# A change to a kernel

A Trainium2 kernel in Tile. Each change is traced through the code before it is run; then its result is given, and at the end why.

## The inputs

From the reference program:

~~~python
D_MODEL = 2048
BATCH = 1
SEQ = 256
DEPTH = 2
N_EVEN = (DEPTH + 1) // 2
N_ODD = DEPTH // 2
A_HEAD_DIM = 64
A_HEADS = D_MODEL // 128
A_KV_HEADS = A_HEADS // 8
A_WIDTH = A_HEADS * A_HEAD_DIM
A_KV_WIDTH = A_KV_HEADS * A_HEAD_DIM
WINDOW = 128
A_BLOCK = 128
ROPE_THETA = 10000.0
B_HEAD_DIM = 128
B_HEADS = (D_MODEL // 2) // B_HEAD_DIM
B_WIDTH = B_HEADS * B_HEAD_DIM
B_CHUNK = 16
LB_FLOOR = 1e-30
C_HEAD_DIM = 128
C_HEADS = D_MODEL // C_HEAD_DIM
C_WIDTH = C_HEADS * C_HEAD_DIM
C_BLOCK = 128
EVEN_SPLITS = [A_WIDTH, A_KV_WIDTH, A_KV_WIDTH, A_WIDTH, B_WIDTH, B_WIDTH, B_WIDTH, B_WIDTH]
EVEN_IN = sum(EVEN_SPLITS)
EVEN_MIX = A_WIDTH + B_WIDTH
ODD_IN = 4 * C_WIDTH
EPS = 1e-6
HEAD_DIM = 128
N_HEADS = D_MODEL // HEAD_DIM
BRANCH_WIDTH = N_HEADS * HEAD_DIM
DSWA_PATTERNS = ((128, 1), (512, 4), (2048, 16))
N_GROUPS = 3
DSWA_QBLOCK = 128
MOBA_BLOCK = 256
MOBA_TOPK = 3
MOBA_QCHUNK = 16
N_MIXERS = 2
N_A = (DEPTH + 1) // 2
N_B = DEPTH // 2
NEG = -1e30
def setup_inputs(seed=0):
    out = dict(first_inputs(seed))
    for name, value in second_inputs(seed + 1).items():
        if name != "x":
            out[name + "_2"] = value
    return out
def setup_inputs(seed=0):
    import zlib
    import numpy as np
    out = dict(_drawn_inputs(seed))
    spreads = {}
    factors = {'ln_even': 4.323,
     'q_norm_a': 8.0,
     'k_norm_a': 8.0,
     'sinks_a': 8.0,
     'g_norm_b': 6.285,
     'ln_odd': 5.235,
     'norm_w_2': 8.0,
     'mod_b_2': 5.685,
     'final_norm_w_2': 2.843}
    for name, (base, spread) in spreads.items():
        noise = np.random.default_rng([zlib.crc32(name.encode()), seed]).standard_normal(out[name].shape)
        drawn = base * np.exp(spread * noise) if base else spread * noise
        out[name] = __import__('jax').numpy.asarray(drawn.astype(out[name].dtype))
    for name, factor in factors.items():
        out[name] = (out[name] * factor).astype(out[name].dtype)
    return out
~~~

## The kernel

This version passes the check below. Parts that the changes do not touch are left out, as marked.

~~~python
from collections import deque
from contextlib import ExitStack
import numpy as np
import concourse.bass as bass
import concourse.tile as tile
from concourse import mybir
from concourse._compat import with_exitstack
F32 = mybir.dt.float32
F32R = mybir.dt.float32r
I32 = mybir.dt.int32
AF = mybir.ActivationFunctionType
ALU = mybir.AluOpType
AX = mybir.AxisListType
D = 2048
NT = 256
NKC = 16
EPS = 1e-6
NEG = -1e30
RAW_B, HI_B, LO_B = 4, 5, 4
PAGE_B, T2_B = 9, 10
C_ID, C_ONE, C_NONE, C_NU, C_LT, C_LE, C_LET, C_GTT, C_COS, C_SIN = (
    0, 128, 256, 384, 512, 640, 768, 896, 1024, 1088)
C_W = 1152
L_W = 1536
def _consts():
    i = np.arange(128)
    cp = np.zeros((128, C_W), np.float32)
    cp[:, C_ID:C_ID + 128] = np.eye(128)
    cp[:, C_ONE:C_ONE + 128] = 1.0
    cp[:, C_NONE:C_NONE + 128] = -1.0
    cp[:, C_NU:C_NU + 128] = -(i[:, None] > i[None, :]).astype(np.float32)
    cp[:, C_LT:C_LT + 128] = i[:, None] < i[None, :]
    cp[:, C_LE:C_LE + 128] = i[None, :] <= i[:, None]
    cp[:, C_LET:C_LET + 128] = i[:, None] <= i[None, :]
    cp[:, C_GTT:C_GTT + 128] = i[:, None] > i[None, :]
    half = 32
    inv = (1.0 / (np.float32(10000.0) ** (np.arange(half, dtype=np.float32) / np.float32(half))))
    ang = np.arange(NT, dtype=np.float32)[:, None] * inv.astype(np.float32)[None, :]
    cos = np.cos(ang).astype(np.float32).reshape(2, 128, half).transpose(1, 0, 2)
    sin = np.sin(ang).astype(np.float32).reshape(2, 128, half).transpose(1, 0, 2)
    cp[:, C_COS:C_COS + 64] = cos.reshape(128, 64)
    cp[:, C_SIN:C_SIN + 64] = sin.reshape(128, 64)
    ce = np.zeros((128, L_W), np.float32)
    for l in range(7):
        m = 1 << l
        same = (i[:, None] // (2 * m)) == (i[None, :] // (2 * m))
# ... lines 47 to 50 left out
    dist = t[:, None] - t[None, :]
    for g, ok in enumerate([(dist >= 0) & (dist <= 128), (dist >= 0) & (dist % 4 == 0),
                            (dist >= 0) & (dist % 16 == 0), dist >= 0]):
        dm = np.where(ok, dist, 1e33).astype(np.float32)
        cd[:, g * 384:g * 384 + 128] = dm[:128, :128]
        cd[:, g * 384 + 128:g * 384 + 384] = dm[128:, :]
    return cp, ce, cd
class Act:
    def __init__(self):
        self.hi = [None] * 4
        self.lo = [None] * 4
class Chunk:
    def __init__(self, w, c0, n, mode="x", bm=False, done=None, done_b=None, kind="in"):
        self.w, self.c0, self.n, self.mode, self.bm = w, c0, n, mode, bm
        self.done, self.done_b, self.kind = done, done_b, kind
        self.ps = None
        self.pieces = []
        self.started = set()
class Raw:
    def __init__(self, kind, src, k, n):
        self.kind, self.src, self.k, self.n = kind, src, k, n
        self.t = None
        self.left = 0
class Piece:
    def __init__(self, raw, k0, nk, n, kc0):
        self.raw, self.k0, self.nk, self.n, self.kc0 = raw, k0, nk, n, kc0
        self.hi = self.lo = None
class ModUnit:
    def __init__(self, raw, part, col, kg, j):
        self.raw, self.part, self.col, self.kg, self.j = raw, part, col, kg, j
@with_exitstack
def two_stacks_kernel(ctx: ExitStack, tc: tile.TileContext, A, out, layers="EODM"):
    nc = tc.nc
    V, S, G, PE = nc.vector, nc.scalar, nc.gpsimd, nc.tensor
    P = lambda **k: ctx.enter_context(tc.tile_pool(**k))
    p_c = P(name="c", bufs=1)
    p_act = P(name="act", bufs=12)
    p_raw = P(name="raw", bufs=RAW_B)
    p_hi = P(name="whi", bufs=HI_B)
    p_lo = P(name="wlo", bufs=LO_B)
    p_pg = P(name="pg", bufs=PAGE_B)
    p_t2 = P(name="t2", bufs=T2_B)
    p_sm = P(name="sm", bufs=40)
    p_ps = P(name="ps", bufs=2, space=bass.MemoryType.PSUM)
    p_pb = P(name="pb", bufs=4, space=bass.MemoryType.PSUM)
    p_dr = P(name="dr", bufs=1, space=bass.MemoryType.DRAM)
    def page(n="pg"):
        return p_pg.tile([128, 1024], F32, tag="pg", name=n)
    def t2(n="t2"):
        return p_t2.tile([128, 512], F32, tag="t2", name=n)
    def sm(n="sm"):
        return p_sm.tile([128, 16], F32, tag="sm", name=n)
    def bank(n="bk"):
        return p_pb.tile([128, 512], F32, tag="b", name=n)
    def act32r(n):
        return p_act.tile([128, 4, 256], F32R, tag="a", name=n)
    def mm(o, l, r, start=True, stop=True, **k):
        PE.matmul(o, l, r, start=start, stop=stop, skip_group_check=True, **k)
    def tr(o, i):
        PE.transpose(o, i, ident)
    def act(o, i, f, **k):
        S.activation(o, i, f, **k)
    def tt(o, a, b, op):
        V.tensor_tensor(o, a, b, op=op)
    def ts(o, a, s1, s2, op0, op1=None):
        if op1 is None:
            V.tensor_scalar(o, a, s1, None, op0=op0)
        else:
            V.tensor_scalar(o, a, s1, s2, op0=op0, op1=op1)
    def stt(o, a, s, b, op0, op1):
        V.scalar_tensor_tensor(o, a, s, b, op0=op0, op1=op1)
    MUL, ADD, SUB, MAX, MIN = ALU.mult, ALU.add, ALU.subtract, ALU.max, ALU.min
    x = p_c.tile([128, 2, D], F32, name="x")
    cp = p_c.tile([128, C_W], F32, name="cp")
    mh = p_c.tile([128, 16], F32, name="mh")
    cs = p_c.tile([128, 16], F32, name="cs")
    x1 = p_c.tile([1, 128], F32, name="x1")
    ident = cp[:, C_ID:C_ID + 128]
    ones = cp[:, C_ONE:C_ONE + 128]
    pri, bg = deque(), deque()
    width = [2]
    def adv(g):
        try:
            next(g)
            return True
        except StopIteration:
            return False
    def pump(npri=1):
        for _ in range(npri):
            if pri and not adv(pri[0]):
                pri.popleft()
        for g in list(bg)[:width[0]]:
            if not adv(g):
                bg.remove(g)
    def flush_pri():
        while pri:
            if not adv(pri[0]):
                pri.popleft()
    def flush_until(cond, what):
        n = 0
        while not cond():
            pump()
            n += 1
            assert n < 4000, what
# ... lines 155 to 159 left out
    def dma_ahead(most=RAW_B):
        while raws and live_raw[0] < most:
            r = raws.popleft()
            r.t = p_raw.tile([128, 2048], F32, tag="r", name="raw")
            nc.sync.dma_start(r.t.rearrange("p (k n) -> p k n", n=r.n), r.src)
            live_raw[0] += 1
    def raw_done(r):
        r.left -= 1
        if r.left == 0:
            live_raw[0] -= 1
    def split_hi():
        while hi_ptr and n_hi[0] < HI_B and hi_ptr[0].raw.t is not None:
            p = hi_ptr.popleft()
            p.hi = p_hi.tile([128, 1024], F32R, tag="h", name="whi")
            act(p.hi, p.raw.t[:, p.k0 * p.n:(p.k0 + p.nk) * p.n], AF.Copy)
            n_hi[0] += 1
    def split_lo(maxmod=2):
        nm = 0
        while units:
            u = units[0]
            if u.raw.t is None:
                return
            if isinstance(u, ModUnit):
                if nm >= maxmod:
                    return
                nm += 1
                mod_unit(u)
            else:
                if n_lo[0] >= LO_B or u.hi is None:
                    return
                u.lo = p_lo.tile([128, 1024], F32R, tag="l", name="wlo")
                V.tensor_sub(u.lo, u.raw.t[:, u.k0 * u.n:(u.k0 + u.nk) * u.n], u.hi.bitcast(F32))
                n_lo[0] += 1
            units.popleft()
            raw_done(u.raw)
            dma_ahead()
    def ahead():
        split_hi()
        split_lo()
        dma_ahead()
        split_hi()
    def release(p):
        p.hi = p.lo = None
        n_hi[0] -= 1
        n_lo[0] -= 1
# ... lines 205 to 207 left out
    def mod_unit(u):
        key = (u.part, u.col)
        src = u.raw.t[:, u.j * 512:(u.j + 1) * 512]
        kc = u.kg * 4 + u.j
        if kc == 0:
            mod_acc[key] = t2("macc")
            ts(mod_acc[key], src, cs[:, 0:1], None, MUL)
        else:
            stt(mod_acc[key], src, cs[:, kc:kc + 1], mod_acc[key], MUL, ADD)
        if kc == NKC - 1:
            bg.appendleft(mod_fin(key))
    def mod_fin(key):
# ... lines 220 to 226 left out
        bk = bank("mb")
# ... lines 228 to 231 left out
        if col == 3:
# ... lines 233 to 243 left out
            dr = p_dr.tile([D], F32, name=f"mod{i}{p}")
            G.dma_start(dr.rearrange("(a b) -> a b", b=128), r[0:16, 0:128])
            mod_row[part] = dr
    def mod_units(parts):
# ... lines 248 to 258 left out
        return us
    def silu_gen(ps, dst, after=None):
        a = dst
        act(a, ps, AF.Abs)
        yield
        act(a, a, AF.Exp, scale=-1.0)
        yield
        act(a, a, AF.Ln, bias=1.0)
        yield
        stt(a, ps, 0.0, a, MIN, SUB)
        yield
        act(a, a, AF.Exp)
        yield
        tt(a, a, ps, MUL)
        if after is not None:
            after()
    def silu2_gen(ps, dst):
        act(dst, ps, AF.Tanh, scale=0.5)
        yield
        stt(dst, dst, 1.0, ps, ADD, MUL)
    class Norm:
        def __init__(self, s_src, sh_src=None):
            self.s_src, self.sh_src = s_src, sh_src
            self.ss = None
            self.xs = [None] * 4
            self.sb = {}
            self.idx = [0, 0]
            self.h = {}
            self.r = {}
            self.sh = None
            self.ht = Act()
        def prefetch(self, c0, n):
            t = t2("sb")
            G.dma_start(t[:, 0:n], self.s_src()[c0:c0 + n].partition_broadcast(128))
            self.sb[c0] = t
        def load_shift(self):
            if self.sh_src is not None:
                self.sh = [page("sh"), page("sh")]
                for k in range(2):
                    G.dma_start(self.sh[k], self.sh_src()[k * 1024:(k + 1) * 1024].partition_broadcast(128))
        def chunk(self, c0, n, bs, last=True):
# ... lines 300 to 303 left out
            if self.xs[q] is None:
                self.xs[q] = p_act.tile([128, 2, 512], F32, tag="a", name="xs")
# ... lines 306 to 312 left out
            if len(bs) == 2:
                tt(self.xs[q][:, :, o:o + n], x[:, :, c0:c0 + n],
                   sb[:, None, 0:n].to_broadcast([128, 2, n]), MUL)
            else:
                b = bs[0]
                tt(self.xs[q][:, b, o:o + n], x[:, b, c0:c0 + n], sb[:, 0:n], MUL)
        def rstd(self, b):
            r = sm("rstd")
            V.tensor_reduce(r[:, 0:1], self.ss[:, b * 8:b * 8 + 8], axis=AX.X, op=ADD)
            ts(r[:, 0:1], r[:, 0:1], 1.0 / D, EPS, MUL, ADD)
            G.tensor_tensor(r[:, 1:2], r[:, 0:1], mh[:, 0:1], op=ALU.pow)
            self.r[b] = r[:, 1:2]
        def hq(self, b):
            self.h[b] = [page("h"), page("h")]
            for q in range(4):
                o = self.h[b][q // 2][:, (q % 2) * 512:(q % 2) * 512 + 512]
                if self.sh is not None:
                    stt(o, self.xs[q][:, b, :], self.r[b],
                        self.sh[q // 2][:, (q % 2) * 512:(q % 2) * 512 + 512], MUL, ADD)
                else:
                    ts(o, self.xs[q][:, b, :], self.r[b], None, MUL)
        def T(self, b, q, ht):
            if ht.hi[q] is None:
                ht.hi[q] = act32r("hhi")
                ht.lo[q] = act32r("hlo")
            src = self.h[b][q // 2]
            bk = bank("hT")
            for j in range(4):
                c = (q % 2) * 512 + j * 128
                tr(bk[:, j * 128:(j + 1) * 128], src[:, c:c + 128])
            bv = bk.rearrange("p (k t) -> p k t", k=4)
            hi = ht.hi[q][:, :, b * 128:(b + 1) * 128]
            act(hi, bv, AF.Copy)
            V.tensor_sub(ht.lo[q][:, :, b * 128:(b + 1) * 128], bv, hi.bitcast(F32))
    yt = [Act()]
    def yT_gen(pg, q, gate=None):
        Y = yt[0]
# ... lines 350 to 352 left out
        yield
        yv = pg.rearrange("p (b f) -> p b f", b=2)
        Y.hi[q] = hi = act32r("yhi")
        lo = act32r("ylo")
        for k2 in range(2):
            bk = bank("yT")
            for k in range(2):
                for b in range(2):
                    kc = k2 * 2 + k
                    tr(bk[:, (k * 2 + b) * 128:(k * 2 + b + 1) * 128], yv[:, b, kc * 128:(kc + 1) * 128])
            bv = bk.rearrange("p (k t) -> p k t", k=2)
            act(hi[:, k2 * 2:k2 * 2 + 2, :], bv, AF.Copy)
            V.tensor_sub(lo[:, k2 * 2:k2 * 2 + 2, :], bv, hi[:, k2 * 2:k2 * 2 + 2, :].bitcast(F32))
            yield
        Y.lo[q] = lo
    def v3(ps):
        return ps.rearrange("p (b f) -> p b f", b=2)
    def ev_T(ps, scale, dst):
        t = page("qk")
        act(t, ps, AF.Copy, scale=scale)
        tv = t.rearrange("p (b f) -> p b f", b=2)
        yield
        o = page("qkT")
        for k2 in range(2):
            bk = bank("qkT")
            for k in range(2):
                for b in range(2):
                    hh = k2 * 2 + k
                    tr(bk[:, (k * 2 + b) * 128:(k * 2 + b + 1) * 128], tv[:, b, hh * 128:(hh + 1) * 128])
            if k2 == 0:
                act(o[:, 0:512], bk, AF.Copy)
            else:
                V.tensor_copy(o[:, 512:1024], bk)
            yield
        dst.append(o.rearrange("p (h t) -> p h t", h=4))
    def ev_copy(ps, dst):
        t = page("v")
        act(t, ps, AF.Copy)
        dst.append(t.rearrange("p (b f) -> p b f", b=2))
        yield
    def ev_silu(ps, dst):
        t = page("sg")
        yield from silu_gen(ps, t)
        dst.append(t.rearrange("p (b f) -> p b f", b=2))
    def ev_silu2(ps, dst):
        t = page("sg")
        yield from silu2_gen(ps, t)
        dst.append(t.rearrange("p (b f) -> p b f", b=2))
    def layer_E():
        cl = p_c.tile([128, L_W], F32, tag="cl", name="cl")
        nc.sync.dma_start(cl, A["const_e"])
        W = A["w_in_even"][0]
        tb = p_pg.tile([128, 1024], F32, tag="pg", name="ropetab")
        ms = p_t2.tile([128, 512], F32, tag="t2", name="emisc")
        gn = ms[:, 0:128]
        qw, kw = ms[:, 128:192], ms[:, 192:256]
# ... lines 409 to 420 left out
        G.dma_start(lbt, A["lower_bounds"][0].rearrange("(h p) -> p h", p=128))
        cos = cp[:, C_COS:C_COS + 64].rearrange("p (b f) -> p b f", b=2)
        sin = cp[:, C_SIN:C_SIN + 64].rearrange("p (b f) -> p b f", b=2)
        tabs = []
        def prepare():
            for k, (w, sc) in enumerate([(qw, 0.125), (kw, 1.0)]):
                Ct = tb[:, k * 256:k * 256 + 128].rearrange("p (b f) -> p b f", b=2)
                St = tb[:, k * 256 + 128:k * 256 + 256].rearrange("p (b f) -> p b f", b=2)
                w1 = w[:, None, 0:32].to_broadcast([128, 2, 32])
                w2 = w[:, None, 32:64].to_broadcast([128, 2, 32])
                stt(Ct[:, :, 0:32], cos, sc, w1, MUL, MUL)
                stt(Ct[:, :, 32:64], cos, sc, w2, MUL, MUL)
                stt(St[:, :, 0:32], sin, -sc, w2, MUL, MUL)
                stt(St[:, :, 32:64], sin, sc, w1, MUL, MUL)
                tabs.append((Ct, St))
            tt(lb, lbt, lbt, SUB)
# ... lines 437 to 439 left out
            tt(lb, lb, lb, SUB)
            ts(col1, lb, -1.0, 1.0, MUL, ADD)
            ts(colA, lb, 1e-30, None, MAX)
            tt(colk, lb, colA, SUB)
            act(colC, col1, AF.Ln)
            act(colA, colA, AF.Ln, scale=float(2.0 ** 60))
            ts(colA, colA, float(60 * np.log(2.0)), None, SUB)
            tt(colCA, colC, colA, SUB)
        st = {}
        def rope(src, H, tab, outp):
            Ct, St = tab
            n = H * 64
            s4 = src.rearrange("p b (h d) -> p b h d", d=64)
            sq = page("sq")
            sv = sq[:, 0:2 * n].rearrange("p (b n) -> p b n", b=2)
            act(sv, src, AF.Square)
            yield
            r = sm("rq")
# ... lines 458 to 516 left out
        def ev_g(ps, c):
            t = page("ag")
            yield from silu_gen(ps, t)
            while st["ny", c] < 4:
                yield
            y = st.pop(("y", c)).rearrange("p b f -> p (b f)")
            tt(y, y, t, MUL)
            bg.appendleft(yT_gen(y, c, gate=late))
# ... lines 525 to 607 left out
        def ev_bq(ps, hf):
            t = page("bq")
            yield from silu_gen(ps, t)
            st["bq", hf] = t
            bg.append(levels(hf))
        def ev_bi(ps, hf):
            t = page("bi")
            act(t, ps, AF.Copy)
            st["bi", hf] = t.rearrange("p (b f) -> p b f", b=2)
            yield
        def ev_bg(ps, hf):
            t = page("bg")
            yield from silu_gen(ps, t)
            t4 = t.rearrange("p (g d) -> p g d", d=128)
            tt(t4, t4, gn[:, None, :].to_broadcast([128, 8, 128]), MUL)
            st["bg", hf] = t.rearrange("p (b f) -> p b f", b=2)
        def levels(hf):
# ... lines 625 to 639 left out
            def expo(l):
                m = 1 << l
                E = page("E")
                act(vw(E, m)[:, :, 1, :], vw(Pp, m)[:, :, 1, :], AF.Exp)
                act(vw(E, m)[:, :, 0, :], vw(Sp, m)[:, :, 0, :], AF.Exp)
                return E
            def factors(l, E):
                m = 1 << l
                vE, vP, vS = vw(E, m), vw(Pp, m), vw(Sp, m)
                if l < 7:
                    nb = 512 // m
                    tt(vS[:, :, 0, :], vS[:, :, 0, :], vP[:, :, 1, m - 1:m].to_broadcast([128, nb, m]), ADD)
                    tt(vP[:, :, 1, :], vP[:, :, 1, :], vP[:, :, 0, m - 1:m].to_broadcast([128, nb, m]), ADD)
                tt(vE[:, :, 1, :], vE[:, :, 1, :], vw(q, m)[:, :, 1, :], MUL)
                tt(vE[:, :, 0, :], vE[:, :, 0, :], vw(k, m)[:, :, 0, :], MUL)
# ... lines 655 to 670 left out
            E = expo(0)
# ... lines 672 to 674 left out
            for l in range(1, 8):
# ... lines 676 to 679 left out
                E = En
                yield
            del En
            yield
            products(7, E)
            del E, Sp, Pp, q, k
            while ("bi", hf) not in st:
                yield
# ... lines 688 to 690 left out
            for b in range(2):
                bk = bank("oB")
                for h in range(4):
                    w = slice(h * 128, (h + 1) * 128)
                    mm(bk[:, w], Ad[b][:, w], v[:, b, w], stop=(b == 0))
                    if b == 1:
                        mm(bk[:, w], Ax[:, w], v[:, 0, w], start=False)
                o = t2("oB")
                act(o, bk, AF.Copy)
                os_.append(o)
            yield
            r = sm("rB")
            for b in range(2):
                sq = t2("sqB")
                act(sq, os_[b], AF.Square)
                V.tensor_reduce(r[:, b * 4:b * 4 + 4], h4(sq), axis=AX.X, op=ADD)
            ts(r[:, 0:8], r[:, 0:8], 1.0 / 128, EPS, MUL, ADD)
            r2 = sm("rB2")
            G.tensor_tensor(r2[:, 0:8], r[:, 0:8], mh[:, 0:8], op=ALU.pow)
            while ("bg", hf) not in st:
                yield
            yield
            sg = st.pop(("bg", hf))
            y = page("yb")
            yv = y.rearrange("p (b f) -> p b f", b=2)
            for b in range(2):
                tt(h4(os_[b]), h4(os_[b]), r2[:, b * 4:b * 4 + 4, None].to_broadcast([128, 4, 128]), MUL)
                tt(yv[:, b, :], os_[b], sg[:, b, :], MUL)
            bg.appendleft(yT_gen(y, 2 + hf, gate=None))
            yield
        ch = []
        c = lambda c0, n, f, mode="x", bm=False: ch.append(Chunk(W, c0, n, mode, bm, done=f))
        c(1024, 256, lambda ps: pri.append(ev_kv(ps)), bm=True)
        for k in range(2):
            c(3328 + 512 * k, 512, lambda ps, k=k: pri.append(ev_f(ps, k)), "w")
            c(2304 + 512 * k, 512, lambda ps, k=k: pri.append(ev_bq(ps, k)), "w")
            c(4352 + 512 * k, 512, lambda ps, k=k: pri.append(ev_bi(ps, k)))
            c(5376 + 512 * k, 512, lambda ps, k=k: pri.append(ev_bg(ps, k)))
        for k in range(2):
            c(512 * k, 512, lambda ps, k=k: pri.append(ev_q(ps, k)))
        for k in range(2):
            c(1280 + 512 * k, 512, lambda ps, k=k: pri.append(ev_g(ps, k)))
        return ch, None
    def layer_O():
        W = A["w_in_odd"][0]
        def head(st, h):
            qT, kT, v, sg, y = st["q"][0], st["k"][0], st["v"][0], st["g"], st["y"]
            z = bank("z")
            mm(z[:, 0:256], kT[:, h, 0:128], qT[:, h, :])
            mm(z[:, 256:384], kT[:, h, 128:256], qT[:, h, 128:256])
            a = t2("oa")[:, 0:384]
            z = z[:, 0:384]
            act(a, z, AF.Abs)
            act(a, a, AF.Exp, scale=-1.0)
            act(a, a, AF.Ln, bias=1.0)
            yield
            nl = t2("onl")[:, 0:384]
            ls = t2("ols")[:, 0:384]
            stt(nl, z, 0.0, a, MAX, ADD)
            stt(ls, z, 0.0, a, MIN, SUB)
            dg = lambda t: t.rearrange("p (a b) -> p a b", b=128)[:, 0:3:2, :]
            lt = cp[:, None, C_LT:C_LT + 128].to_broadcast([128, 2, 128])
            tt(dg(nl), dg(nl), lt, MUL)
            yield
            yield
            rc = bank("rc")
            nu, no = cp[:, C_NU:C_NU + 128], cp[:, C_NONE:C_NONE + 128]
            mm(rc[:, 0:256], nu, nl[:, 0:256], stop=False)
            mm(rc[:, 128:256], no, nl[:, 256:384], start=False)
            mm(rc[:, 256:384], nu, nl[:, 256:384], start=False)
            tt(ls, ls, rc[:, 0:384], ADD)
            act(ls, ls, AF.Exp)
            yield
            tt(dg(ls), dg(ls), lt, MUL)
            yield
            yield
            while not st["g"]:
                yield
            o = bank("oO")
            vh = lambda b: v[:, b, h * 128:(h + 1) * 128]
            mm(o[:, 0:128], ls[:, 0:128], vh(0))
            mm(o[:, 128:256], ls[:, 128:256], vh(0), stop=False)
            mm(o[:, 128:256], ls[:, 256:384], vh(1), start=False)
            tt(y[:, :, h * 128:(h + 1) * 128], o[:, 0:256].rearrange("p (b f) -> p b f", b=2),
               st["g"][0][:, :, h * 128:(h + 1) * 128], MUL)
            st["n"] += 1
            if st["n"] == 4:
                bg.appendleft(yT_gen(st["yp"], st["i"], gate=late if st["i"] >= 2 else None))
                st.clear()
            yield
        def start(st):
            st["yp"] = page("yO")
            st["y"] = st["yp"].rearrange("p (b f) -> p b f", b=2)
            for h in range(4):
                bg.append(head(st, h))
        def then(gen, f):
            yield from gen
            f()
        ch = []
        for g in range(4):
            st = {"q": [], "k": [], "v": [], "g": [], "n": 0, "i": g}
            add512(ch, W, g * 512, g == 0,
                   lambda ps, st=st: pri.append(ev_T(ps, 128.0 ** -0.5, st["q"])))
            add512(ch, W, 2048 + g * 512, False, lambda ps, st=st: pri.append(ev_T(ps, 1.0, st["k"])))
            add512(ch, W, 4096 + g * 512, False,
                   lambda ps, st=st: pri.append(then(ev_copy(ps, st["v"]), lambda: start(st))))
            add512(ch, W, 6144 + g * 512, False, lambda ps, st=st: pri.append(ev_silu(ps, st["g"])))
        return ch, None
    def add512(ch, W, c0, first, f):
        if not first:
            ch.append(Chunk(W, c0, 512, "x", False, done=f))
            return
        ch.append(Chunk(W, c0, 256, "x", True, done=lambda ps: None))
        a = ch[-1]
        ch.append(Chunk(W, c0 + 256, 256, "x", False, done=f))
        ch[-1].join = a
    def layer_DM(which):
        W = A["a_w_in_2"][0] if which == "D" else A["b_w_in_2"][0]
        NG = 3 if which == "D" else 1
        cl_h = []
        def setup():
            if which == "D" or "D" not in layers:
                t = p_c.tile([128, L_W], F32, tag="cl", name="cld")
                nc.sync.dma_start(t, A["const_d"])
                cl_h.append(t)
                dm_const[:] = [t]
            else:
                cl_h.append(dm_const[0])
        def head(st, tri, g, h):
            hg = st["i"] * 4 + h
            slope = float(2.0 ** (-8.0 * (hg + 1) / 16))
            qT, kT, v = tri["q"][0], tri["k"][0], tri["v"][0]
            dm = cl_h[0][:, (g if which == "D" else 3) * 384:(g if which == "D" else 3) * 384 + 384]
            sp = bank("s")
            mm(sp[:, 0:128], qT[:, h, 0:128], kT[:, h, 0:128])
            mm(sp[:, 128:384], qT[:, h, 128:256], kT[:, h, :])
            s = t2("sD")
            stt(s[:, 0:384], dm, -slope, sp[:, 0:384], MUL, ADD)
            yield
            m = sm("mD")
            V.tensor_reduce(m[:, 0:1], s[:, 0:128], axis=AX.X, op=MAX, negate=True)
            V.tensor_reduce(m[:, 1:2], s[:, 128:384], axis=AX.X, op=MAX, negate=True)
            if g > 0:
                mo = st["m", h]
                tt(m[:, 0:2], m[:, 0:2], mo[:, 0:2], MIN)
                tt(m[:, 4:6], m[:, 0:2], mo[:, 0:2], SUB)
                act(m[:, 4:6], m[:, 4:6], AF.Exp)
            act(s[:, 0:128], s[:, 0:128], AF.Exp, bias=m[:, 0:1], accum_out=m[:, 2:3])
            act(s[:, 128:384], s[:, 128:384], AF.Exp, bias=m[:, 1:2], accum_out=m[:, 3:4])
            yield
            yield
            if g > 0:
                tt(mo[:, 2:4], mo[:, 2:4], m[:, 4:6], MUL)
                tt(m[:, 2:4], m[:, 2:4], mo[:, 2:4], ADD)
            pb = bank("pT")
            for k in range(3):
                tr(pb[:, k * 128:(k + 1) * 128], s[:, k * 128:(k + 1) * 128])
            pT = t2("pTD")
            act(pT[:, 0:384], pb[:, 0:384], AF.Copy)
            yield
            yield
            last = g == NG - 1
            if last:
                while not st["z"]:
                    yield
            o = bank("oD")
            vh = lambda b: v[:, b, h * 128:(h + 1) * 128]
            mm(o[:, 0:128], pT[:, 0:128], vh(0))
            mm(o[:, 128:256], pT[:, 128:256], vh(0), stop=False)
            mm(o[:, 128:256], pT[:, 256:384], vh(1), start=False)
            orun = st["o"][:, :, h * 128:(h + 1) * 128]
            ov = o[:, 0:256].rearrange("p (b f) -> p b f", b=2)
            if last:
                ts(m[:, 6:8], m[:, 2:4], 2.0, None, MUL)
                V.reciprocal(m[:, 8:10], m[:, 6:8])
            if g == 0 and not last:
                act(orun, ov, AF.Copy)
            elif g > 0:
                for b in range(2):
                    stt(orun[:, b, :], orun[:, b, :], m[:, 4 + b:5 + b], ov[:, b, :], MUL, ADD)
            if last:
                src = ov if NG == 1 else orun
                for b in range(2):
                    stt(orun[:, b, :], src[:, b, :], m[:, 8 + b:9 + b],
                        st["z"][0][:, b, h * 128:(h + 1) * 128], MUL, MUL)
                st["n"] += 1
                if st["n"] == 4:
                    bg.appendleft(yT_gen(st["yp"], st["i"], gate=late if st["i"] >= 2 else None))
                    st.clear()
            else:
                st["m", h] = m
            tri["n"] += 1
            if tri["n"] == 4:
                tri.clear()
            yield
        def start(st, tri, g):
            if g == 0:
                st["yp"] = page("yD")
                st["o"] = st["yp"].rearrange("p (b f) -> p b f", b=2)
            for h in range(4):
                bg.append(head(st, tri, g, h))
        def then(gen, f):
            yield from gen
            f()
        ch = []
        for i in range(4):
            st = {"z": [], "n": 0, "i": i}
            for g in range(NG):
                tri = {"q": [], "k": [], "v": [], "n": 0}
                b0 = g * 3 * D + i * 512
                add512(ch, W, b0, i == 0 and g == 0,
                       lambda ps, tri=tri: pri.append(ev_T(ps, 128.0 ** -0.5, tri["q"])))
                add512(ch, W, b0 + D, False, lambda ps, tri=tri: pri.append(ev_T(ps, 1.0, tri["k"])))
                add512(ch, W, b0 + 2 * D, False,
                       lambda ps, tri=tri, st=st, g=g: pri.append(
                           then(ev_copy(ps, tri["v"]), lambda: start(st, tri, g))))
            add512(ch, W, 3 * NG * D + i * 512, False, lambda ps, st=st: pri.append(ev_silu2(ps, st["z"])))
        return ch, setup
    dm_const = []
    late_flag = [False]
    def late():
        return late_flag[0]
    def out_chunks(w, gate, nxt):
        ch = []
        for c0, n in ((0, 512), (512, 512), (1024, 512), (1536, 256), (1792, 256)):
            bm = c0 == 1792
            def evac(ps, bs, c0=c0, n=n, bm=bm):
                pv = v3(ps)[:, :, 0:n]
                gb = gates.pop(c0) if gate is not None and bs[-1] == 1 else gates.get(c0)
                if gate is not None:
                    if len(bs) == 2:
                        tmp = page("gx").rearrange("p (b f) -> p b f", b=2)[:, :, 0:n]
                        tt(tmp, pv, gb[:, None, 0:n].to_broadcast([128, 2, n]), MUL)
                        yield
                        tt(x[:, :, c0:c0 + n], x[:, :, c0:c0 + n], tmp, ADD)
                    else:
                        b = bs[0]
                        tmp = t2("gx")[:, 0:n]
                        tt(tmp, pv[:, b, :], gb[:, 0:n], MUL)
                        tt(x[:, b, c0:c0 + n], x[:, b, c0:c0 + n], tmp, ADD)
                else:
                    if len(bs) == 2:
                        tt(x[:, :, c0:c0 + n], x[:, :, c0:c0 + n], pv, ADD)
                    else:
                        b = bs[0]
                        tt(x[:, b, c0:c0 + n], x[:, b, c0:c0 + n], pv[:, b, :], ADD)
                if not bm:
                    yield
                nxt.chunk(c0, n, bs)
                if bm:
                    nxt.rstd(bs[0])
                    if final[0]:
                        store(nxt, bs[0])
                    else:
                        nxt.hq(bs[0])
            k = Chunk(w, c0, n, "x", bm, kind="out")
            k.evac = evac
            if bm:
                def done_b(ps, b, evac=evac):
                    flush_pri()
                    for _ in evac(ps, [b]):
                        pass
                k.done_b = done_b
                k.done = lambda ps: None
            else:
                k.done = lambda ps, evac=evac: pri.append(evac(ps, [0, 1]))
            ch.append(k)
# ... lines 958 to 960 left out
    def store(nn, b):
        ov = out[0].rearrange("(b p) f -> p b f", p=128)
        for q in range(4):
            o = t2("fo")
            ts(o, nn.xs[q][:, b, :], nn.r[b], None, MUL)
            nc.sync.dma_start(ov[:, b, q * 512:(q + 1) * 512], o)
    korder = {"E": (2, 3, 0, 1), "O": (0, 1, 2, 3), "D": (0, 1, 2, 3), "M": (0, 1, 2, 3)}
    def make_pieces(c, order=(0, 1, 2, 3)):
        wv = c.w.rearrange("(k p) n -> p k n", p=128)
        rk = 4 if c.n == 512 else 8
        starts = [q * 4 for q in order] if rk == 4 else [order[0] // 2 * 8, order[2] // 2 * 8]
        for r0 in starts:
            r = Raw("w", wv[:, r0:r0 + rk, c.c0:c.c0 + c.n], rk, c.n)
            r.left = 2
            for j in range(2):
                c.pieces.append(Piece(r, j * rk // 2, rk // 2, c.n, r0 + j * rk // 2))
        c.k_first, c.k_last = c.pieces[0].kc0, c.pieces[-1].kc0 + c.pieces[-1].nk - 1
        return c.pieces
# ... lines 979 to 990 left out
    with tc.manual_schedule():
# ... lines 992 to 994 left out
        def load_x(b):
            for k in range(2):
                nc.sync.dma_start(x[:, b, k * 1024:(k + 1) * 1024], xv[:, b, k * 1024:(k + 1) * 1024])
        plans = []
        norms = [norm_of[l]() for l in layers] + [norm_of["F"]()]
        for li, l in enumerate(layers):
            ch, setup = lay[l]()
            oc = out_chunks(w_out[l], gate_of[l], norms[li + 1])
            ws = []
            for c in ch:
                ws += make_pieces(c)
            mu = mod_units(mods[l]) if set(layers) & set("DM") else []
            seq, k = [], 0
            span = max(1, len(ws) - 16)
            for j, p in enumerate(ws):
                seq.append(p)
                while k < len(mu) and 16 + k * (span - 16) / len(mu) <= j:
# ... lines 1012 to 1026 left out
        def silu_c():
            G.dma_start(cs, A["c_2"][0].rearrange("(p k) -> p k", k=16))
            yield
            e1, e2 = sm("c1"), sm("c2")
            act(e1, cs, AF.Abs)
            act(e1, e1, AF.Exp, scale=-1.0)
            act(e1, e1, AF.Ln, bias=1.0)
            yield
            stt(e2, cs, 0.0, e1, MIN, SUB)
            act(e2, e2, AF.Exp)
            yield
            tt(cs, cs, e2, MUL)
        norm = norms[0]
        lnr = [page("lnr"), page("lnr")]
        for k in range(2):
            S.dma_start(lnr[k][0:1, :], norm.s_src()[k * 1024:(k + 1) * 1024].unsqueeze(0))
        load_x(0)
        nc.sync.dma_start(cp, A["const_p"])
        dma_ahead(1)
        load_x(1)
        dma_ahead()
        V.memset(x1, 1.0)
        for q in range(4):
            norm.sb[q * 512] = bk = bank("lnb")
            mm(bk, x1, lnr[q // 2][0:1, (q % 2) * 512:(q % 2) * 512 + 512])
        for b in range(2):
            for c0 in range(0, D, 512):
                norm.chunk(c0, 512, [b])
            norm.rstd(b)
            norm.hq(b)
            if b == 0:
                split_hi()
                split_lo()
        norm.sb.clear()
        del lnr
        def mm_step(c, p, bs, act_, kcs=None):
            flush_until(lambda: (split_hi(), split_lo(), dma_ahead(), p.lo is not None)[-1], "split")
            if c.ps is None:
                while len(pri) > 1 and getattr(c, "join", None) is None:
                    pump()
                c.ps = c.join.ps if getattr(c, "join", None) is not None else \
                    p_ps.tile([128, 1024], F32, tag="m", name="ps")
                c.off = 256 if getattr(c, "join", None) is not None else 0
            hi = p.hi.rearrange("p (k n) -> p k n", n=p.n)
            lo = p.lo.rearrange("p (k n) -> p k n", n=p.n)
            for k in range(p.nk):
                kc = p.kc0 + k
                ah, al = act_.hi[kc // 4][:, kc % 4, :], act_.lo[kc // 4][:, kc % 4, :]
                if c.mode == "x":
                    pv = c.ps.rearrange("p (b f) -> p b f", b=2)
                    for b in bs:
                        o = pv[:, b, c.off:c.off + c.n]
                        w = slice(b * 128, (b + 1) * 128)
                        st_ = kc == c.k_first
                        mm(o, ah[:, w], hi[:, k, :], start=st_, stop=False)
                        mm(o, ah[:, w], lo[:, k, :], start=False, stop=False)
                        mm(o, al[:, w], hi[:, k, :], start=False, stop=kc == c.k_last)
                else:
                    pv = c.ps.rearrange("p (f t) -> p f t", f=4)
                    for f in range(4):
                        w = slice(f * 128, (f + 1) * 128)
                        st_ = kc == c.k_first and f % 2 == 0
                        mm(pv[:, f, :], hi[:, k, w], ah, start=st_, stop=False)
                        mm(pv[:, f, :], hi[:, k, w], al, start=False, stop=False)
                        mm(pv[:, f, :], lo[:, k, w], ah, start=False, stop=kc == c.k_last)
        for li, (l, ch, setup, oc, po) in enumerate(plans):
            norm, nxt = norms[li], norms[li + 1]
            width[0] = 3 if l == "E" else 2
            yt[0] = Act()
            late_flag[0] = False
            if setup is not None:
                setup()
            for ci, c in enumerate(ch):
                if c.bm:
                    ht = norm.ht
# ... lines 1102 to 1105 left out
                    for b in range(2):
                        for j, p in enumerate(c.pieces):
                            for tb_, tq in hooks.get((b, j), []):
                                norm.T(tb_, tq, ht)
# ... lines 1110 to 1138 left out
            def prefetch(c):
                if gate_of[l] is not None:
                    t = t2("gate")
                    G.dma_start(t[:, 0:c.n], mod_row[gate_of[l]][c.c0:c.c0 + c.n].partition_broadcast(128))
                    gates[c.c0] = t
                nxt.prefetch(c.c0, c.n)
            def need(q):
                flush_until(lambda: yt[0].lo[q] is not None, f"y{q}")
            def run(c, ps_, bs=(0, 1), rel=True):
                for p in ps_:
                    need(p.kc0 // 4)
                    mm_step(c, p, bs, yt[0])
                    if rel:
                        release(p)
                    ahead()
                    pump()
# ... lines 1155 to 1187 left out
_INS = ['x', 'ln_even', 'w_in_even', 'q_norm_a', 'k_norm_a', 'sinks_a', 'lower_bounds', 'g_norm_b', 'w_out_even',
        'ln_odd', 'w_in_odd', 'w_out_odd', 'c_2', 'norm_w_2', 'mod_w_2', 'mod_b_2', 'a_w_in_2', 'a_w_out_2',
        'b_w_in_2', 'b_w_out_2', 'final_norm_w_2']
def kernel(**inputs):
# ... lines 1192 to 1197 left out
    src = {n: np.ascontiguousarray(inputs[n]) for n in _INS}
    src["const_p"], src["const_e"], src["const_d"] = _consts()
    for name, a in src.items():
        arrays[f"in_{name}_dram"] = a
        aps[name] = nc.dram_tensor(f"in_{name}_dram", a.shape, _mybir.dt.from_np(a.dtype), kind="ExternalInput").ap()
    o = nc.dram_tensor("out_0_dram", (1, NT, D), F32, kind="ExternalOutput").ap()
# ... lines 1204 to 1208 left out
~~~

## The check

Each version is built for the chip and then run in the instruction-level simulator with its race detector on. The run must end, and the outputs must be finite and agree with the reference within bounds. A version can fail by a data race, a semaphore race, a deadlock, NaN or inf, wrong values, a read of memory that it has not written, or a refusal by the build. The simulator fills memory that was never written with NaN and refuses most reads of bytes that still belong to an earlier tile. Tile gives a tile its slot at its first write; tiles of one tag take their slots in the order in which the code first writes them, while other ready work may be reordered; a deadlock over slots is found when the kernel is built.

## Change 1, to the kernel above

~~~diff
--- before.py
+++ after.py
@@ -17,7 +17,7 @@
 EPS = 1e-6
 NEG = -1e30
 RAW_B, HI_B, LO_B = 4, 5, 4
-PAGE_B, T2_B = 9, 10
+PAGE_B, T2_B = 10, 10
 C_ID, C_ONE, C_NONE, C_NU, C_LT, C_LE, C_LET, C_GTT, C_COS, C_SIN = (
     0, 128, 256, 384, 512, 640, 768, 896, 1024, 1088)
 C_W = 1152
@@ -94,10 +94,10 @@
     p_ps = P(name="ps", bufs=2, space=bass.MemoryType.PSUM)
     p_pb = P(name="pb", bufs=4, space=bass.MemoryType.PSUM)
     p_dr = P(name="dr", bufs=1, space=bass.MemoryType.DRAM)
-    def page(n="pg"):
-        return p_pg.tile([128, 1024], F32, tag="pg", name=n)
-    def t2(n="t2"):
-        return p_t2.tile([128, 512], F32, tag="t2", name=n)
+    def page(n="pg", dt=F32):
+        return p_pg.tile([128, 1024], dt, tag="pg", name=n)
+    def t2(n="t2", dt=F32):
+        return p_t2.tile([128, 512], dt, tag="t2", name=n)
     def sm(n="sm"):
         return p_sm.tile([128, 16], F32, tag="sm", name=n)
     def bank(n="bk"):
@@ -106,6 +106,13 @@
         return p_act.tile([128, 4, 256], F32R, tag="a", name=n)
     def mm(o, l, r, start=True, stop=True, **k):
         PE.matmul(o, l, r, start=start, stop=stop, skip_group_check=True, **k)
+    def mm3(o, l, r, start=True, stop=True):
+        mm(o, l[0], r[0], start=start, stop=False)
+        mm(o, l[0], r[1], start=False, stop=False)
+        mm(o, l[1], r[0], start=False, stop=stop)
+    def split(hi, lo, src):
+        act(hi, src, AF.Copy)
+        V.tensor_sub(lo, src, hi.bitcast(F32))
     def tr(o, i):
         PE.transpose(o, i, ident)
     def act(o, i, f, **k):
@@ -125,6 +132,8 @@
     mh = p_c.tile([128, 16], F32, name="mh")
     cs = p_c.tile([128, 16], F32, name="cs")
     x1 = p_c.tile([1, 128], F32, name="x1")
+    cr = p_c.tile([128, 256], F32R, name="cr")
+    no, nu = cr[:, 0:128], cr[:, 128:256]
     ident = cp[:, C_ID:C_ID + 128]
     ones = cp[:, C_ONE:C_ONE + 128]
     pri, bg = deque(), deque()
@@ -372,24 +381,26 @@
         act(t, ps, AF.Copy, scale=scale)
         tv = t.rearrange("p (b f) -> p b f", b=2)
         yield
-        o = page("qkT")
+        hi, lo = page("qkThi", F32R), page("qkTlo", F32R)
         for k2 in range(2):
             bk = bank("qkT")
             for k in range(2):
                 for b in range(2):
                     hh = k2 * 2 + k
                     tr(bk[:, (k * 2 + b) * 128:(k * 2 + b + 1) * 128], tv[:, b, hh * 128:(hh + 1) * 128])
-            if k2 == 0:
-                act(o[:, 0:512], bk, AF.Copy)
-            else:
-                V.tensor_copy(o[:, 512:1024], bk)
-            yield
-        dst.append(o.rearrange("p (h t) -> p h t", h=4))
+            split(hi[:, k2 * 512:k2 * 512 + 512], lo[:, k2 * 512:k2 * 512 + 512], bk)
+            yield
+        dst.extend(t.rearrange("p (h t) -> p h t", h=4) for t in (hi, lo))
     def ev_copy(ps, dst):
-        t = page("v")
-        act(t, ps, AF.Copy)
-        dst.append(t.rearrange("p (b f) -> p b f", b=2))
-        yield
+        hi, lo = page("vhi", F32R), page("vlo", F32R)
+        act(hi, ps, AF.Copy)
+        yield
+        V.tensor_sub(lo, ps, hi.bitcast(F32))
+        dst.extend(t.rearrange("p (b f) -> p b f", b=2) for t in (hi, lo))
+        yield
+    def then(gen, f):
+        yield from gen
+        yield from f()
     def ev_silu(ps, dst):
         t = page("sg")
         yield from silu_gen(ps, t)
@@ -734,43 +745,49 @@
     def layer_O():
         W = A["w_in_odd"][0]
         def head(st, h):
-            qT, kT, v, sg, y = st["q"][0], st["k"][0], st["v"][0], st["g"], st["y"]
-            z = bank("z")
-            mm(z[:, 0:256], kT[:, h, 0:128], qT[:, h, :])
-            mm(z[:, 256:384], kT[:, h, 128:256], qT[:, h, 128:256])
+            y, v = st["y"], st["v"]
+            z = st["z", h]
             a = t2("oa")[:, 0:384]
-            z = z[:, 0:384]
             act(a, z, AF.Abs)
             act(a, a, AF.Exp, scale=-1.0)
             act(a, a, AF.Ln, bias=1.0)
             yield
             nl = t2("onl")[:, 0:384]
-            ls = t2("ols")[:, 0:384]
             stt(nl, z, 0.0, a, MAX, ADD)
+            ls = a
             stt(ls, z, 0.0, a, MIN, SUB)
+            del st["z", h], z
             dg = lambda t: t.rearrange("p (a b) -> p a b", b=128)[:, 0:3:2, :]
             lt = cp[:, None, C_LT:C_LT + 128].to_broadcast([128, 2, 128])
             tt(dg(nl), dg(nl), lt, MUL)
             yield
+            nh, nlo = t2("onh", F32R)[:, 0:384], t2("onlo", F32R)[:, 0:384]
+            split(nh, nlo, nl)
+            yield
             yield
             rc = bank("rc")
-            nu, no = cp[:, C_NU:C_NU + 128], cp[:, C_NONE:C_NONE + 128]
-            mm(rc[:, 0:256], nu, nl[:, 0:256], stop=False)
-            mm(rc[:, 128:256], no, nl[:, 256:384], start=False)
-            mm(rc[:, 256:384], nu, nl[:, 256:384], start=False)
+            for k, t in enumerate((nh, nlo)):
+                mm(rc[:, 0:256], nu, t[:, 0:256], start=k == 0, stop=False)
+                mm(rc[:, 128:256], no, t[:, 256:384], start=False, stop=False)
+                mm(rc[:, 256:384], nu, t[:, 256:384], start=False, stop=k == 1)
             tt(ls, ls, rc[:, 0:384], ADD)
+            yield
             act(ls, ls, AF.Exp)
             yield
             tt(dg(ls), dg(ls), lt, MUL)
             yield
+            wh, wl = nh, nlo
+            split(wh, wl, ls)
             yield
             while not st["g"]:
                 yield
+            yield
             o = bank("oO")
-            vh = lambda b: v[:, b, h * 128:(h + 1) * 128]
-            mm(o[:, 0:128], ls[:, 0:128], vh(0))
-            mm(o[:, 128:256], ls[:, 128:256], vh(0), stop=False)
-            mm(o[:, 128:256], ls[:, 256:384], vh(1), start=False)
+            vh = lambda b: [t[:, b, h * 128:(h + 1) * 128] for t in v]
+            w = lambda k: [t[:, k * 128:(k + 1) * 128] for t in (wh, wl)]
+            mm3(o[:, 0:128], w(0), vh(0))
+            mm3(o[:, 128:256], w(1), vh(0), stop=False)
+            mm3(o[:, 128:256], w(2), vh(1), start=False)
             tt(y[:, :, h * 128:(h + 1) * 128], o[:, 0:256].rearrange("p (b f) -> p b f", b=2),
                st["g"][0][:, :, h * 128:(h + 1) * 128], MUL)
             st["n"] += 1
@@ -782,10 +799,17 @@
             st["yp"] = page("yO")
             st["y"] = st["yp"].rearrange("p (b f) -> p b f", b=2)
             for h in range(4):
+                z = bank("z")
+                q = lambda w: [t[:, h, w] for t in st["q"]]
+                k = lambda w: [t[:, h, w] for t in st["k"]]
+                mm3(z[:, 0:256], k(slice(0, 128)), q(slice(0, 256)))
+                mm3(z[:, 256:384], k(slice(128, 256)), q(slice(128, 256)))
+                zs = t2("oz")[:, 0:384]
+                act(zs, z[:, 0:384], AF.Copy)
+                st["z", h] = zs
                 bg.append(head(st, h))
-        def then(gen, f):
-            yield from gen
-            f()
+                yield
+            del st["q"], st["k"]
         ch = []
         for g in range(4):
             st = {"q": [], "k": [], "v": [], "g": [], "n": 0, "i": g}
@@ -817,16 +841,7 @@
             else:
                 cl_h.append(dm_const[0])
         def head(st, tri, g, h):
-            hg = st["i"] * 4 + h
-            slope = float(2.0 ** (-8.0 * (hg + 1) / 16))
-            qT, kT, v = tri["q"][0], tri["k"][0], tri["v"][0]
-            dm = cl_h[0][:, (g if which == "D" else 3) * 384:(g if which == "D" else 3) * 384 + 384]
-            sp = bank("s")
-            mm(sp[:, 0:128], qT[:, h, 0:128], kT[:, h, 0:128])
-            mm(sp[:, 128:384], qT[:, h, 128:256], kT[:, h, :])
-            s = t2("sD")
-            stt(s[:, 0:384], dm, -slope, sp[:, 0:384], MUL, ADD)
-            yield
+            s, v = tri["s", h], tri["v"]
             m = sm("mD")
             V.tensor_reduce(m[:, 0:1], s[:, 0:128], axis=AX.X, op=MAX, negate=True)
             V.tensor_reduce(m[:, 1:2], s[:, 128:384], axis=AX.X, op=MAX, negate=True)
@@ -845,8 +860,9 @@
             pb = bank("pT")
             for k in range(3):
                 tr(pb[:, k * 128:(k + 1) * 128], s[:, k * 128:(k + 1) * 128])
-            pT = t2("pTD")
-            act(pT[:, 0:384], pb[:, 0:384], AF.Copy)
+            del tri["s", h], s
+            pT = [t2("pTh", F32R)[:, 0:384], t2("pTl", F32R)[:, 0:384]]
+            split(pT[0], pT[1], pb[:, 0:384])
             yield
             yield
             last = g == NG - 1
@@ -854,10 +870,11 @@
                 while not st["z"]:
                     yield
             o = bank("oD")
-            vh = lambda b: v[:, b, h * 128:(h + 1) * 128]
-            mm(o[:, 0:128], pT[:, 0:128], vh(0))
-            mm(o[:, 128:256], pT[:, 128:256], vh(0), stop=False)
-            mm(o[:, 128:256], pT[:, 256:384], vh(1), start=False)
+            vh = lambda b: [t[:, b, h * 128:(h + 1) * 128] for t in v]
+            p = lambda k: [t[:, k * 128:(k + 1) * 128] for t in pT]
+            mm3(o[:, 0:128], p(0), vh(0))
+            mm3(o[:, 128:256], p(1), vh(0), stop=False)
+            mm3(o[:, 128:256], p(2), vh(1), start=False)
             orun = st["o"][:, :, h * 128:(h + 1) * 128]
             ov = o[:, 0:256].rearrange("p (b f) -> p b f", b=2)
             if last:
@@ -887,11 +904,21 @@
             if g == 0:
                 st["yp"] = page("yD")
                 st["o"] = st["yp"].rearrange("p (b f) -> p b f", b=2)
+            gi = g if which == "D" else 3
+            dm = cl_h[0][:, gi * 384:gi * 384 + 384]
             for h in range(4):
+                slope = float(2.0 ** (-8.0 * (st["i"] * 4 + h + 1) / 16))
+                q = lambda w: [t[:, h, w] for t in tri["q"]]
+                k = lambda w: [t[:, h, w] for t in tri["k"]]
+                sp = bank("s")
+                mm3(sp[:, 0:128], q(slice(0, 128)), k(slice(0, 128)))
+                mm3(sp[:, 128:384], q(slice(128, 256)), k(slice(0, 256)))
+                s = t2("sD")
+                stt(s[:, 0:384], dm, -slope, sp[:, 0:384], MUL, ADD)
+                tri["s", h] = s
                 bg.append(head(st, tri, g, h))
-        def then(gen, f):
-            yield from gen
-            f()
+                yield
+            del tri["q"], tri["k"]
         ch = []
         for i in range(4):
             st = {"z": [], "n": 0, "i": i}
@@ -1046,6 +1073,7 @@
         load_x(1)
         dma_ahead()
         V.memset(x1, 1.0)
+        act(cr, cp[:, C_NONE:C_NONE + 256], AF.Copy)
         for q in range(4):
             norm.sb[q * 512] = bk = bank("lnb")
             mm(bk, x1, lnr[q // 2][0:1, (q % 2) * 512:(q % 2) * 512 + 512])
~~~

### Trace

1. Diff order.
- `PAGE_B` 9 to 10: tag "pg" grows 4096 B per partition.
- `page`, `t2` take a dtype; element size is unchanged.
- `mm3` and `split` are new; `cr` [128,256] F32R is new, with views `no`, `nu`.
- `ev_T` yields hi/lo pages; `ev_copy` yields hi/lo with one extra step; `then` moves out and does `yield from f()`.
- O `head`: scores arrive through `st["z", h]`; `ls = a`; `nh`/`nlo` serve twice. O `start` is a generator making four "oz" tiles.
- D/M `head`: scores arrive through `tri["s", h]`; `pT` is a pair; `start` is a generator.
- `act(cr, ...)` is added after the loads.

2. Does SBUF hold it? Visible bytes per partition after the change: x 16384, cp 4608, mh 64, cs 64, x1 512, cl 6144, cr 1024 make 28800. act 12*4096=49152, raw 32768, whi 20480, wlo 16384, pg 40960, t2 20480, sm 2560 make 182784. The sum is 211584. The Trainium skill's SBUF page gives about 208 KiB usable, leaving about 1,200. Constant tiles in left-out lines cannot be added, so the printed sum fits narrowly.

3. `cr`: it copies columns 256..511 of `cp`. `C_NONE`=256 gives `cr[:,0:128]` = -1, and `C_NU`=384 gives `cr[:,128:256]`. Names `no, nu` match. Its DMA precedes the `act`, and Tile orders the pair. Only `head` of O, much later, reads `cr` in the printed lines.

4. Operand legality. Every `mm3` pair is F32R against F32R: q, k, v, `pT`, `wh`/`wl`. `nu` and `no` are F32R against `nh`/`nlo`. All are written through F32R outputs by `split`, `ev_copy` or `act(cr, ...)`. The two `tensor_sub` inputs are one PSUM and one SBUF, or both SBUF, all starting at partition 0. No instruction takes two PSUM tensors. Transposes still see F32 `tv` and `s`. In O, `split(nh, nlo, nl)` reads SBUF only.

5. PSUM flags. By the Trainium skill's PSUM page, a first matmul clears bits over the bank, not data. In z, columns 0:256 finish all three products before the start at 256:384: data stays. In `rc`, only k=0's first matmul starts; columns 0:256 get bits set, 128:256 accumulate `no`, 256:384 have clear bits and overwrite. At k=1 all accumulate. In `oO`, 128:256 starts with w(1), and w(2) adds with start=False. Correct, and each bank is one tile.

6. Algebra. z = k.T q as before: stationary k(0:128), moving q(0:256), then k(128:256) with q(128:256). D uses q stationary and k moving, as before. `stt(ls, z, 0.0, a, MIN, SUB)` now writes onto `a`, its own second input, element for element; `nl` read `a` earlier. The same shape of in-place use stands in `silu_gen`, `stt(a, ps, 0.0, a, MIN, SUB)`. The value is min(z,0)-a. The omitted lo*lo product is no larger than fp32-level error here.

7. Dictionary lifetimes. Can `st.clear()` or `tri.clear()` precede `del st["q"]`? In O the last product waits for `st["g"]`, filled by `ev_silu`, queued in `pri` behind `start`; so `start` ends first. In D, non-last heads need no z, but head 3 is appended just before the last yield, and needs several advances and a place among the first two of `bg`; the printed `pump` advances `pri[0]` each time, so the `del` comes first. `del tri["s", h], s` follows the last read of `s`.

8. Tag "m" of pool "ps", 2 slots. `ev_copy` holds its `ps` through the `tensor_sub`. `mm_step` pumps `while len(pri) > 1` before a fresh tile, so at most one undrained `ps` stands beside the new one. No block.

9. "b" tag, 4 slots: z or sp is written and drained inside one step of `start`; `rc` likewise, with `tt(ls, ls, rc...)` before the yield. These tiles do not straddle steps.

10. "t2", 10 slots, in O at width 2. First pump: oz0, a0. Second: oz1, nl0 (oz0 ends), a1. Third: oz2, nh0, nlo0 with oz1, a0, a1, nl0: 7 at that moment; then nl0 ends and nl1 comes. Fourth: oz3, nh1, nlo1: a0, nh0, nlo0, a1, nl1, nh1, nlo1, oz2, oz3 = 9. Afterwards 8 until a0 ends at `split(wh, wl, ls)`, then fewer. A `macc` tile makes 10. `mod_fin` and the modulation schedule are left out, so a second accumulator at that pump cannot be counted. Middle: heads 2 and 3 start as 0 and 1 end. Last: the next `start` comes after four chunks, about 32 pieces; two pairs of about 11 advances plus the wait for g end near 30. The margin is thin, but the printed lines do not exceed ten.

11. "t2" in D: s0..s3, then each head swaps s for two pT. With two heads waiting for z: 4 + s2, s3 = 6. Room remains.

12. "pg", 10 slots. D, i=3, g=1, worst at v: yp of i=2 (gated by `late`), yp of i=3, old v pair, q pair, k pair, new v pair = 10. With i=3, g=0: old v pair, z, yp, q pair, k pair, new v pair = 10. During `ev_T` of k: q pair, t, hi, lo plus up to four older = 9. The tenth page added by `PAGE_B` is what covers these. Older heads take about 12 pumps, so the extreme seldom occurs. O, i=3: 5 in k plus v pair, sg, yp = 8. Shift-page timing lies in left-out lines.

13. Weighing. No race, bad operand or wrong value was found. The riskiest new access is the `nh1`, `nlo1` write in the fourth pump at nine live tiles, ten with one accumulator. What remains is a slot deadlock depending on unseen modulation lines, or the narrow SBUF total. The forecast is a pass.

Verdict before the run: it passes the check (chance of passing: 64 in 100).

### Result

The version passed the check.

## Why change 1 passed

A near version deadlocked:

~~~text
DeadlockException: Deadlock detected!
Tile vlo_15859 (needed by I-15884, InstTensorTensor from kernel.py::398) is waiting for a slot of tag 'pg' of pool 'pg' (bufs=9); all of that tag's slots are held by qkThi_15502, qkThi_15692, qkTlo_15503, qkTlo_15693, vhi_15267, vhi_15858, vlo_15268, yD_13242, yD_15306.
Tile raw_15935 (needed by I-15936, InstDMACopy from kernel.py::173) is waiting for a slot of tag 'r' of pool 'raw' (bufs=4); all of that tag's slots are held by raw_15789, raw_15835, raw_15838, raw_15882.
If the tiles on a line above must be live at the same time, raise bufs= for their tag or give some of them another tag.
  line 1232, in kernel: with _tile.TileContext(nc) as tc:
~~~

From that version to this one:

~~~diff
--- before.py
+++ after.py
@@ -18,5 +18,5 @@
 NEG = -1e30
 RAW_B, HI_B, LO_B = 4, 5, 4
-PAGE_B, T2_B = 9, 10
+PAGE_B, T2_B = 10, 10
 C_ID, C_ONE, C_NONE, C_NU, C_LT, C_LE, C_LET, C_GTT, C_COS, C_SIN = (
     0, 128, 256, 384, 512, 640, 768, 896, 1024, 1088)
~~~

The tightest printed place is the "pg" tag while a new v pair is written in layer D, and `PAGE_B, T2_B = 10, 10` keeps it right. That number is the only difference from the near version.

With `bufs=9`, the message lists two `yD`, `vhi_15267`/`vlo_15268`, two `qkThi`, two `qkTlo` and `vhi_15858`: nine. `vlo_15859`, written by the `tensor_sub` in `ev_copy`, needs a tenth.

`yD_15306` follows that old v pair, as `start` does at g=0, and no z page is held, so this is likely the v chunk of g=1. The gap from `yD_13242`, 2064 ids, fits D's ten chunks per i; the value of i is not named, i=3 likely.

Old v pages end only when their four heads have run `mm3`, q and k pages only when the next `start` has run, and a `yD` page only when its `yT_gen` has transposed it. Those instructions come later in the code, and `with tc.manual_schedule():` makes each engine issue its instructions in the order written, so no slot frees. The raw tile is probably stuck behind this.

The deciding rule: tiles of one tag take slots in code order, and `tc.manual_schedule()` keeps the written order on each engine, so ten pages live together in that order need ten slots.

On a chip. No chip run of this version is shown, and a pass in the simulator leaves that open.

The trace in hindsight. The forecast was right. Step 12 decided it: its first list, `yp` twice, old v, q, k and new v pairs, is the message's nine plus `vlo_15859`.

At least two of its statements are false. "Older heads take about 12 pumps, so the extreme seldom occurs": a D head takes 6 advances, and a gated `yT_gen` put first by `appendleft` holds one of `width[0]` = 2 places, so four heads take about 24 pumps, the 24 pieces of three chunks (gate lines left out, so likely). The near run met the extreme.
"5 in k plus v pair, sg, yp = 8": 5+2+1+1 is 9.

Steps 2, 10 and 12 rested partly on left-out lines; the pass settles their space and slot doubts.

To carry over. When a change splits pages of a shared tag into hi/lo pairs, list every page live at the last write of the widest stage, including results held by a gated generator that also takes a pump place, and compare that count with `bufs`.
